# A change to a kernel

A Trainium2 kernel in raw Bass. Each change is traced through the code before it is run; then its result is given, and at the end why.

## The inputs

From the reference program:

~~~python
D_MODEL = 1024
BATCH = 1
SEQ = 512
DEPTH = 2
GRID_W = 64
CTX_LEN = 256
N_MIXERS = 3
CHUNK = 64
CONV_K = 3
Q_BLOCK = 128
ROPE_BASE = 10000.0
EPS = 1e-6
ADA_CHUNKS = 6
GDN_HEADS = 8
GDN_HEAD_K = 128
GDN_HEAD_V = 128
GDN_KW = GDN_HEADS * GDN_HEAD_K
GDN_VW = GDN_HEADS * GDN_HEAD_V
GDN_IN = 2 * GDN_KW + 2 * GDN_VW + 4 * GDN_HEADS
SSD_INNER = 2 * D_MODEL
SSD_HEAD_DIM = 64
SSD_HEADS = SSD_INNER // SSD_HEAD_DIM
SSD_GROUPS = 8
SSD_STATE = 128
SSD_GN = SSD_GROUPS * SSD_STATE
SSD_CONV_CH = SSD_INNER + 2 * SSD_GN
SSD_IN = SSD_INNER + SSD_CONV_CH + 2 * SSD_HEADS
MLA_HEADS = 16
MLA_NOPE = 64
MLA_ROPE = 32
MLA_V = 64
MLA_Q_RANK = 768
MLA_KV_RANK = 256
MLA_IN = MLA_Q_RANK + MLA_KV_RANK + MLA_ROPE
N_EXPERTS = 16
EXPERT_FF = 1024
EC_CAPACITY = 2
F32 = jnp.float32
DEPTH_2 = 1
SSM_WIDTH = D_MODEL // 2
SSM_GROUP = 16
SSM_GROUPS = SSM_WIDTH // SSM_GROUP
SSM_STATE = 64
DT_MIN = 1e-3
DT_MAX = 1e-1
CONV_CH = D_MODEL // 2
HEAD_DIM = 64
N_KV_HEADS = 2
def setup_inputs(seed=0):
    out = dict(first_inputs(seed))
    for name, value in second_inputs(seed + 1).items():
        if name != "x":
            out[name + "_2"] = value
    return out
def setup_inputs(seed=0):
    import zlib
    import numpy as np
    out = dict(_drawn_inputs(seed))
    spreads = {}
    factors = {'norm2_g': 2.678,
     'gdn_norm_g': 3.623,
     'ssd_conv_b': 4.507,
     'ssd_d': 3.591,
     'ssd_norm_g': 2.787,
     'mix_norm_g_2': 2.871,
     'ssm_lam_re_2': 200.0,
     'q_norm_g_2': 25.196,
     'k_norm_g_2': 29.177,
     'cmp_pe_2': 12.184,
     'ffn_norm_g_2': 12.97,
     'ssm_lam_im_2': 38.728,
     'ssm_b_re_2': 52.136,
     'ssm_b_im_2': 51.456,
     'ssm_c_re_2': 52.352,
     'ssm_c_im_2': 51.784,
     'ssm_log_dt_2': 41.296}
    for name, (base, spread) in spreads.items():
        noise = np.random.default_rng([zlib.crc32(name.encode()), seed]).standard_normal(out[name].shape)
        drawn = base * np.exp(spread * noise) if base else spread * noise
        out[name] = jnp.asarray(drawn.astype(out[name].dtype))
    for name, factor in factors.items():
        out[name] = (out[name] * factor).astype(out[name].dtype)
    return out
~~~

## The kernel

This version passes the check below. Parts that the changes do not touch are left out, as marked.

~~~python
from contextlib import ExitStack
import numpy as np
import concourse.bass as bass
from concourse import mybir
F32 = mybir.dt.float32
F32R = mybir.dt.float32r
ALU = mybir.AluOpType
ACT = mybir.ActivationFunctionType
AX = mybir.AxisListType
P = 128
D = 1024
KD = D // P
CTX, SEQ = 256, 512
# ... lines 14 to 38 left out
NCMP, CMPB = SEQ // 32, 32
WU, WCB, WCC, WCX, WQ = 0, 512, 1024, 1536, 2048
WKC, WVC, WKS, WVS, WKW, WVW, WNG, WMG = 2560, 2688, 2816, 2944, 3072, 3200, 3328, 3352
NST = 16
TURN = 6.2831850
GP_PRE, GP_CONV, GP_ACT, R_IN, GO = 48, 24, 48, 24, 8
HALF = dict(ssd=12, ssd_z=12 + 2 * SG, conv=20 + 2 * SG, mix=22 + 2 * SG, ffn=26 + 2 * SG)
JOBS = SEQ // P * NH * 2
# ... lines 47 to 52 stand in the diff
CHUNK = KD * CW
RING = 6
NARROW = 3
NEG = -1e30
# ... lines 57 to 84 left out
def weight_plan():
# ... lines 86 to 114 left out
    for part, pairs in enumerate(FF_PARTS):
# ... lines 116 to 122 left out
USED = {item: n + 1 for n, item in enumerate(PLAN)}
# ... lines 124 to 149 left out
    def do(self, ins, sem=None):
        sem = sem or self.steps
        self.count[sem.name] = self.count.get(sem.name, 0) + 1
        self.last = (sem, self.count[sem.name])
        ins.then_inc(sem, 1)
    def settle(self):
        self.eng.wait_ge(*self.last)
class Signals:
    def __init__(self, new):
# ... lines 159 to 161 left out
        self.vec_steps = new("vec_steps")
        self.act_steps = new("act_steps")
        self.pool_steps = new("pool_steps")
        self.w_used = new("w_used")
# ... lines 166 to 289 left out
        self.s5_b = new("s5_b")
        self.s5_w = new("s5_w")
        self.s5_x = new("s5_x")
        self.s5_y = new("s5_y")
        self.s5_yd = new("s5_yd")
        self.s5_gelu = new("s5_gelu")
        self.s5_u = new("s5_u")
        self.cv_cc = new("cv_cc")
        self.cv_out = new("cv_out")
# ... lines 299 to 305 left out
class States:
    def __init__(self, new):
        self.zr, self.zi = new(), new()
        self.wr, self.wi = new(), new()
        self.xr, self.xi = new(), new()
# ... lines 311 to 313 left out
def build(nc, A):
    with ExitStack() as stack:
        s = Signals(lambda name: stack.enter_context(nc.semaphore(name)))
        w_ready = s.w_ready
        with nc.sbuf_tensor("arena", [P, ARENA], F32) as arena:
            pass
        top = [0]
# ... lines 321 to 327 left out
        def carve(*shape):
            n = int(np.prod(shape))
            a = arena[:, top[0]:top[0] + n]
# ... lines 331 to 337 left out
        ps = stack.enter_context(nc.psum_tensor("ps", [P, 8, 512], F32))
        RT = carve(KD, N)
# ... lines 340 to 368 left out
        S = [carve(HG, P) for _ in range(2)]
# ... lines 370 to 393 left out
        tenth = [RT.rearrange("p a b -> p (a b)")[:, x * HG * P:(x + 1) * HG * P].rearrange("p (a b) -> p a b", a=HG) for x in range(12)]
        rX, rA = tenth[0:6], tenth[6:12]
        top[0] = gend - 4 * NT * 16
# ... lines 397 to 400 left out
        top[0] = g1
# ... lines 402 to 407 left out
        top[0] = arow_at
        arow = carve(2, 2 * CW)
        top[0] = gend
        arow_gdn = carve(2 * CW)
        top[0] = base
# ... lines 413 to 436 left out
        def rounded(name, *shape):
            top[0] += -top[0] % 8
            n = int(np.prod(shape))
# ... lines 440 to 445 left out
        top[0] = ARENA - N - EB * CAPX - 2 * NE - 4 * 8
# ... lines 447 to 453 left out
        top[0] = base + KD * NE * SLOTS
# ... lines 455 to 462 left out
        top[0] = base
# ... lines 464 to 467 left out
        ng = carve(4, 3 * NH)
        kcm = carve(NCMP)
        vcm = carve(P)
        hidc = carve(2, 4, NCMP)
# ... lines 472 to 477 stand in the diff
        asum = carve(96)
        anm = carve(96)
        mixed = carve(KD, SEQ)
        PTb = [mixed[:, 2 * x:2 * x + 2, :].rearrange("p a b -> p (a b)").rearrange("p (k x q) -> p k x q", x=2, q=P) for x in range(2)]
# ... lines 482 to 486 left out
        uT = carve(4, SEQ)
        yg = uT
        ycv = carve(4, SEQ)
        Pb = [(uT, ycv)[x // 2][:, 2 * (x % 2):2 * (x % 2) + 2, :] for x in range(4)]
        Ec, Es = carve(4, SEQ), carve(4, SEQ)
        Bbd = carve(2, 4, P)
        Cbd = carve(2, NST, 32)
        braw, craw = carve(2, 4, 64), carve(2, NST, 16)
        parb, parc = gs1[:, 0, 0, 0:2], gs1[:, 0, 0, 2:4]
        sk, ck, fk, fr = carve(9, NST), carve(9, NST), carve(9, NST), carve(9, NST)
        dt5, r5, f5, nr5, ni5, kr5, ki5, t5, den5 = (carve(NST) for _ in range(9))
# ... lines 498 to 503 stand in the diff
        mact = [kC, vC]
        mt1, mt2 = braw.rearrange("p a b c -> p (a b c)"), craw.rearrange("p a b c -> p (a b c)")
        top[0] = base + KD * N + 6 * N
# ... lines 507 to 515 left out
        f = arena[:, leading_at + 4 * CHUNK:leading_at + 6 * CHUNK].rearrange("p (a b) -> p a b", a=8)
# ... lines 517 to 519 left out
        top[0] = base + KD * N
# ... lines 521 to 536 left out
        s_tmp = arena[:, top[0]:top[0] + NT * 2 * SH].rearrange("p (t h) -> p t h", t=NT)
# ... lines 538 to 557 left out
        top[0] = g0
# ... lines 559 to 642 left out
        def lead(t, half):
            if half == 0:
                return [(0, 4, h_lead[0][:, :, t, :])]
            return [(0, KD - 5, h_lead[1][:, :, t, :]), (KD - 5, 1, h_lead_last[:, :, t, :])]
        def slot_view(slot, shape):
            n = int(np.prod(shape))
# ... lines 649 to 686 left out
        def row_parts(l, e):
            j = e % EB
            x = [(0, slice(CAPX * (j % 2), CAPX * (j % 2) + CAPX), slice(CAPX * h, CAPX * h + CAPX), slice(512 * h, 512 * h + 512)) for h in range(2)]
            c = [(1, slice(CAPC * j, CAPC * j + CAPC), slice(CAPC * q, CAPC * q + CAPC), slice(CW * q, CW * q + CW)) for q in range(4)]
            return x + (c if l == 0 else [])
        LAST_GATE = (2, 0)
        HIDDEN = [(slice(0, 512), 0, 1), (slice(512, 512 + CW), 2, 3)]
# ... lines 694 to 713 left out
        def _(sp):
# ... lines 715 to 728 left out
            def low_blocks(hg):
                for p in range(PAIRS):
# ... lines 731 to 741 left out
                    for u in range(2):
                        for j in range(HG):
                            for x, name in enumerate(("low_u", "low_t")):
# ... lines 745 to 754 left out
            for item in PLAN:
                if item == ADA[2][0]:
                    sp.wait_ge(s.const_in, 16)
                    sp.dma_start(RT, A["tokens"]).then_inc(s.const_in, 16)
                for hg in range(GH // HG):
                    if item == FIRST_OUT[hg]:
                        low_blocks(hg)
                    if item == RECUR_AT[hg]:
                        sp.wait_ge(s.r_o, 2 * PAIRS * (hg + 1))
                        sp.dma_start(RT, A["spill"] if hg else A["tokens"]).then_inc(s.rt_back, 16)
                if item == SPILL_AT:
                    sp.wait_ge(s.resid, 16)
                    sp.dma_start(A["spill"], RT).then_inc(s.spilled, 16)
# ... lines 768 to 774 left out
                if item == ("sx", 0):
                    sp.wait_ge(s.sc_free, 32)
                    sp.dma_start(A["spill"][:, :, CTX:N], RT[:, :, CTX:N]).then_inc(s.spilled, 16)
                if item == BACK_AT:
                    sp.wait_ge(s.w_used, USED[("sz", SI // CW - 1)])
                    sp.dma_start(RT[:, :, CTX:N], A["spill"][:, :, CTX:N]).then_inc(s.rt_back, 16)
            for m in range(KD):
                sp.wait_ge(s.resid, RES_SSD + KD * len(FF_PARTS) + m + 1)
                sp.dma_start(A["out"][m], RT[:, m, CTX:N]).then_inc(s.out_done, 16)
            sp.wait_ge(s.out_done, 16 * KD)
        @block.gpsimd
        def _(pool):
# ... lines 787 to 803 left out
            for d in range(2):
                for x, l in enumerate(LEVELS):
# ... lines 806 to 814 left out
            def low_inverse(n):
                block = lambda x, rows_: x[rows_, :].rearrange("p (r c) -> p r c", c=LOW)
                both, second = slice(0, 64), slice(32, 64)
# ... lines 818 to 847 left out
            def rest_tokens(l):
                tiles = list(range(XT0 if l else 0, NT))
                for i, (t, half) in enumerate([(t, half) for t in tiles for half in range(2)]):
                    pool.wait_ge(s.ht_lead, 12 * l + i + 1)
                    for first, count, high in lead(t, half):
                        at = (4 * half + first) * P
                        g.do(pool.tensor_tensor(h_lo[t][:, at:at + count * P].rearrange("p (m c) -> p m c", c=P),
# ... lines 855 to 877 left out
            def tables(b):
                if b >= 2:
                    pool.wait_ge(s.s5_x, 2 * b - 2)
# ... lines 881 to 900 left out
        def _(pe):
# ... lines 902 to 1211 left out
            def route(l):
# ... lines 1213 to 1224 left out
                def turn(i):
                    t, half = tiles[i // 2], i % 2
# ... lines 1227 to 1279 left out
            def experts(l):
# ... lines 1281 to 1350 left out
                def scatter(q):
                    pe.wait_ge(s.e_spot, SPOTS[l] * (q + 1) - 1 + SPOTS[0] * EB * l)
                    pe.wait_ge(s.e_ylo, NE * l + EB * (q + 1))
                    for m in range(KD):
                        if m >= 2:
                            pe.wait_ge(s.sc_free, acc + KD * q + m - 1)
                        for b in range(2):
                            for half, y in enumerate((Yxhi, Yxlo)):
                                mm = pe.matmul(ps[:, 6 + m % 2, :], y[:, b, m * P:(m + 1) * P], spot_x[:, b, :],
                                               start=(b == 0 and half == 0), stop=(b == 1 and half == 1))
                        if l == 0:
                            for half, y in enumerate((Ychi, Yclo)):
                                mm = pe.matmul(ps[:, 4 + m % 2, 0:CTX], y[:, m * P:(m + 1) * P], spot_c, start=(half == 0), stop=(half == 1))
# ... lines 1364 to 1392 left out
            def ssd_scalars():
                pe.wait_ge(s.tl_step, 2)
                for t in range(NT):
                    for d in range(2):
                        o = slice(64 * t + 32 * d, 64 * t + 32 * d + 32)
# ... lines 1398 to 1400 left out
                for st in range(4):
                    for d in range(2):
                        for half in range(2):
                            q = 64 * d + 32 * half
# ... lines 1405 to 1423 left out
            def ssd_tile(g, i, part):
# ... lines 1425 to 1438 left out
                if part == 0 or i < 3:
                    mm = split_product(ps[:, 4 + 2 * (i % 2) + part, 0:nn], item, state.w, slice(m * P, (m + 1) * P), slice(c0, c0 + nn), g == i == part == 0)
                    if part == (1 if i < 3 else 0):
                        mm.then_inc(s.w_used if i % 2 else s.half_done, 1)
            def ssd_tokens(g):
# ... lines 1444 to 1448 left out
                for t in range(NT):
                    if t >= 4:
                        pe.wait_ge(s.str_out, NT * g + t - 3)
                    c = slice(t * P, (t + 1) * P)
# ... lines 1453 to 1457 left out
            def ssd_scores(g, st):
# ... lines 1459 to 1461 left out
                for d in range(2):
                    cx = slice((CHUNK_OF[d][st] - XT0) * P, (CHUNK_OF[d][st] - XT0 + 1) * P)
# ... lines 1464 to 1525 left out
            def product(out, w, cols_, x, tiles, before=None):
                (wh, wl), (xh, xl) = w, x
                for k in range(tiles):
                    if before:
                        before(k)
                    for n, (a, b) in enumerate(((wh, xh), (wh, xl), (wl, xh))):
# ... lines 1532 to 1534 left out
            def ssd_out():
# ... lines 1536 to 1541 left out
                for i in range(16):
# ... lines 1543 to 1547 left out
                    mm = split_product(ps[:, i % 4, :], item, w, slice((i % 2) * P, (i % 2 + 1) * P), slice(CTX, N))
# ... lines 1549 to 1553 left out
                for m in range(KD):
# ... lines 1555 to 1558 left out
                    product(ps[:, m % 2, :], w, slice(0, P), (y_hi, y_lo), SI // P, split_ready).then_inc(s.w_used, 1)
# ... lines 1560 to 1572 left out
            def project2(w, banks, n=P):
                for i, bank in enumerate(banks):
# ... lines 1575 to 1632 left out
            def attention():
# ... lines 1634 to 1636 left out
                kv = lambda h: slice(HD * (h // 4), HD * (h // 4) + HD)
                for u in range(4 * NH):
                    qt, h = u // NH, u % NH // 2 + 4 * (u % 2)
                    at = NCMP * (4 * qt + h % 4)
                    mm = pe.matmul(ps[:, (7, 4)[h // 4], at:at + NCMP], qT[kv(h), h % 4, qt * P:(qt + 1) * P], kcm[kv(h), :], start=True, stop=True)
                mm.then_inc(s.ao_mm, 1)
                pe.matmul(ps[:, 6, 0:P], cRep, vcm[0:NCMP, :], start=True, stop=True).then_inc(s.ao_mm, 1)
                def scores(n):
# ... lines 1645 to 1647 left out
                    for x in range(2):
                        r = slice(HD * x, HD * x + HD)
                        mm = pe.matmul(ps[:, 2 * (n % 2) + x, 0:nk], qT[r, j, qt * P:(qt + 1) * P], (kS, kW)[b][r, 0:nk], start=True, stop=True)
                    mm.then_inc(s.at_s, 1)
                def turned(n):
                    pe.wait_ge(s.at_o, n + 1)
                    for c, blocks_ in turns_of(n):
                        if c >= 2:
                            pe.wait_ge(s.at_c, c - 1)
                        for y, kb in enumerate(blocks_):
# ... lines 1658 to 1667 left out
                def values(n):
# ... lines 1669 to 1671 left out
                    for c, blocks_ in turns_of(n):
                        pe.wait_ge(s.at_c, c + 1)
                        for kb in blocks_:
                            for x in range(2):
                                r = slice(HD * x, HD * x + HD)
# ... lines 1677 to 1688 left out
                        turned(n - 2)
                    if n >= 3:
                        values(n - 3)
            def s5_input():
# ... lines 1693 to 1716 stand in the diff
                if x == 2 and i >= 1:
                    pe.wait_ge(s.cv_cc, i)
                for k in range(KD):
                    mm = pe.matmul(ps[:, (3 * i + x) % 5, :], w[:, k, (i % 2) * P:(i % 2 + 1) * P], h2[:, k, :], start=(k == 0), stop=(k == KD - 1))
# ... lines 1721 to 1727 stand in the diff
                if x < 2:
                    project2(take(("mg", 1 + x, m)), [bank]).then_inc(s.w_used, 1)
                else:
                    w, src = take((("cvo", "nso")[x - 2], m)), (ycv, oA)[x - 2]
# ... lines 1732 to 1734 left out
            def branches():
                for u in range(UNITS):
# ... lines 1737 to 1740 left out
                        n = 3
                    else:
                        tile = lambda x: mix_tile(u - 4, x)
                        n = 4
# ... lines 1745 to 1752 stand in the diff
                        if u % 2:
# ... lines 1754 to 1769 stand in the diff
                            mm = pe.matmul(ps[:, b + 1 + x, :], w[:, 4 * x + k, :], yg[:, k, :], start=(k == 0), stop=(k == 3))
                    mm.then_inc(s.w_used, 1)
                pe.wait_ge(s.mg_mix, 2 * KD)
# ... lines 1773 to 1781 left out
            def ffn():
                for part, pairs in enumerate(FF_PARTS):
                    for n in pairs:
                        w = take_halves(("fg", n)), take_halves(("fu", n))
                        for x in range(2):
# ... lines 1787 to 1789 left out
                            for b in range(2):
# ... lines 1791 to 1794 left out
                                mm = product(ps[:, 2 * (i % 2) + b, :], w[b], slice(x * P, (x + 1) * P), (h2_hi, h2_lo), KD, split_ready)
# ... lines 1796 to 1800 left out
                    for m in range(KD):
# ... lines 1802 to 1804 left out
                        product(ps[:, 4 + m % 2, :], take_halves(("fd", part, m)), slice(0, P), (f_hi, f_lo), 2 * len(pairs)).then_inc(s.w_used, 1)
# ... lines 1806 to 1821 left out
        def _(act):
            a = Lane(act, s.act_steps)
            def norm(call, sets, layer=None, which=None):
                for k in range(KD):
# ... lines 1826 to 1828 left out
                    a.do(act.activation(nsqb[k % 4][:, c0:c1], RT[:, k, c0:c1], ACT.Square), s.nsq)
                act.wait_ge(s.nsq_sum, KD * call + KD)
                for j, (c0, nn, _) in enumerate(sets):
# ... lines 1832 to 1838 left out
                for k in range(KD):
                    for j, (c0, nn, v) in enumerate(sets):
# ... lines 1841 to 1853 left out
            def ada_row(b):
# ... lines 1855 to 1859 left out
                a.do(act.activation(ada_row_of(b), ps[:, ada_banks(b)[0], :], ACT.Copy), s.ada_row)
# ... lines 1861 to 1865 left out
            a.do(act.activation(tail[:, CTX:N], ps[0:4 * GH, 4, :], ACT.Copy))
            a.do(act.activation(tail[:, 0:CTX], ps[0:4 * GH, 5, 0:CTX], ACT.Copy), s.tl_in)
# ... lines 1868 to 1875 left out
            def gdn_scalars():
# ... lines 1877 to 1879 left out
                a.do(act.activation(rows0[:, 0:512], ps[:, 4, :], ACT.Copy), s.tl_rows)
                a.do(act.activation(rows0[:, 512:768], ps[:, 5, 0:256], ACT.Copy), s.tl_rows)
            def project(hg):
                for i in range(14):
                    if i < 12:
# ... lines 1885 to 1891 left out
                        a.do(act.activation(p[:, 1 + CTX + 1:1 + CTX + 1 + SEQ], ps[:, 2 * (i % 2), :], ACT.Copy), s.gp_pre)
                        a.do(act.activation(p[:, 1:1 + CTX], ps[:, 2 * (i % 2) + 1, 0:CTX], ACT.Copy), s.gp_pre)
# ... lines 1894 to 1915 left out
            def recurrence(hg):
# ... lines 1917 to 1920 left out
                halves_ = lambda u: (slice(64 * u, 64 * u + 64), slice(64 - 64 * u, 128 - 64 * u))
# ... lines 1922 to 1933 left out
                for p in range(PAIRS):
# ... lines 1935 to 1938 left out
                    for u in units:
                        one, two = halves_(u)
                        act.wait_ge(s.r_y, 2 * (3 * n + 2) + u + 1)
                        a.do(act.activation(rY[u][two, :, one], ps[two, own(p, u), 0:64 * HG].rearrange("p (j c) -> p j c", j=HG), ACT.Copy), s.r_u)
                    for u in units:
                        one, two = halves_(u)
                        act.wait_ge(s.r_tu, 2 * (3 * n + 2) + u + 1)
                        a.do(act.activation(rU[2 * (p % 2) + u][one, :, two], ps[one, own(p, u) + 1, 0:64 * HG].rearrange("p (j c) -> p j c", j=HG),
                                            ACT.Copy, scale=-1.0), s.r_u)
                    for u in units:
                        act.wait_ge(s.r_w, 2 * n + u + 1)
                        a.do(act.activation(flat(rX[2 * (p % 3) + u]), ps[:, own(p, u), :], ACT.Copy, scale=-1.0), s.r_nw)
# ... lines 1951 to 1953 left out
                    for u in units:
                        act.wait_ge(s.r_vn, 2 * n + u + 1)
                        a.do(act.activation(flat(vB[u]), ps[:, own(p, u) + 1, :], ACT.Copy), s.r_vnc)
            def gdn_out(hg):
                act.wait_ge(s.r_state, 12 * hg + 12)
                for j in range(HG):
# ... lines 1960 to 1966 left out
                    for b, (c0, nn, _) in enumerate((XSET, CSET)):
# ... lines 1968 to 1974 left out
                    for b, (c0, nn, _) in enumerate((XSET, CSET)):
# ... lines 1976 to 1983 left out
            def route(l):
                tiles = list(range(XT0 if l else 0, NT))
                act.wait_ge(s.lg_mm, 2 * l + 1)
                for c0, nn, vec in MSETS[l]:
                    a.do(act.activation(rk[0:NE, c0:c0 + nn], ps[0:NE, (2, 4)[vec], 0:nn], ACT.Copy), s.sm_exp if vec or l else None)
# ... lines 1989 to 1992 left out
                for i, (t, half) in enumerate([(t, half) for t in tiles for half in range(2)]):
# ... lines 1994 to 1996 left out
                    a.do(act.activation(turned_h[:, i % 8, :], ps[:, 6 + i % 2, :], ACT.Copy))
                    for first, count, high in lead(t, half):
                        a.do(act.activation(high, ps[:, 6 + i % 2, first * P:(first + count) * P].rearrange("p (m c) -> p m c", c=P), ACT.Copy),
# ... lines 2000 to 2004 left out
                for m in range(KD):
                    for b in ((2, 0, 1) if l == 0 else (0, 1)):
                        act.wait_ge(s.ga_mm, i + 1)
                        bank = ps[:, (i - (0, 24)[l]) % 4, :]
                        if b < 2:
                            a.do(act.activation(xs[:, m, 8 * b:8 * b + 8, 0:CAPX], bank.rearrange("p (e c) -> p e c", c=CAPX), ACT.Copy), s.ga_copied)
                        else:
                            a.do(act.activation(xs[:, m, :, CAPX:ns], bank.rearrange("p (e c) -> p e c", c=CAPC), ACT.Copy), s.ga_copied)
                        i += 1
            def experts(l):
# ... lines 2015 to 2020 left out
                def turned_hidden(e):
                    act.wait_ge(s.e_turn, NE * l + e + 1)
                    for x, (to, rows_) in enumerate(turned_views(l)):
                        a.do(act.activation(to, rows_, ACT.Copy), s.e_ht if x == len(MSETS[l]) - 1 else None)
                def lead_rows(e):
# ... lines 2026 to 2028 left out
                    for which, to, at, c in row_parts(l, e):
                        high = (Yxhi[to, e % EB // 2, c], Ychi[to, c])[which]
                        a.do(act.activation(high, ps[at, 4 + which, 0:c.stop - c.start], ACT.Copy), s.e_yhi if c.stop == D and which == len(MSETS[l]) - 1 else None)
# ... lines 2032 to 2043 left out
            def ssd_scalars():
# ... lines 2045 to 2055 left out
                a.do(act.activation(s_rows0, ps[:, 1, :], ACT.Copy), s.tl_rows)
            def chunk_lead(item):
# ... lines 2058 to 2061 left out
                a.do(act.activation(high, slot_view(place(item), shape_of(item)), ACT.Copy), s.w_lead)
            def ssd_copy(g, i):
# ... lines 2064 to 2070 left out
                a.do(act.activation(p[:, CTX + 2:N + 2], ps[:, b, :], ACT.Copy), s.gp_pre)
                if i < 3:
                    a.do(act.activation(p[:, 1:CTX + 1], ps[:, b + 1, 0:CTX], ACT.Copy), s.gp_pre)
# ... lines 2074 to 2082 left out
            def ssd_tokens(g):
                if g in ADA_SSD:
                    ada_row(ADA_SSD[g])
                for t in range(NT):
                    act.wait_ge(s.str_mm, NT * g + t + 1)
                    a.do(act.activation(s_xtok[g % 2][:, t, :], ps[:, 4 + t % 4, 0:2 * P], ACT.Copy))
                    a.do(act.activation(s_Btok[g % 2][:, t, :], ps[:, 4 + t % 4, 2 * P:3 * P], ACT.Copy), s.str_out)
# ... lines 2090 to 2125 left out
            def ssd_out():
                for n in range(2):
                    chunk_lead(("sz", n))
                for i in range(17):
# ... lines 2130 to 2139 left out
                    if i >= 1:
# ... lines 2141 to 2145 left out
                        a.do(act.activation(yT[:, j, :], yT[:, j, :], ACT.Copy, scale=col("snorm", j)), s.sz_n)
# ... lines 2147 to 2159 left out
            def values():
                for n in range(3):
                    act.wait_ge(s.w_used, USED[("bv", n)])
                    if n < 2:
                        a.do(act.activation(vS[:, n, :, :].rearrange("p a b -> p (a b)"), ps[:, n, :], ACT.Copy), s.bv_out)
                    else:
                        a.do(act.activation(ng.rearrange("p a b -> p (a b)"), ps[:, n, 0:4 * 3 * NH], ACT.Sigmoid), s.bv_out)
            def queries_keys():
# ... lines 2168 to 2178 left out
                for i in range(4):
                    a.do(act.activation(dst[i], ps[:, i, :], ACT.Copy), s.bq_copy)
# ... lines 2181 to 2183 left out
                for n in range(4):
                    act.wait_ge(s.w_used, USED[("bk", n)])
                    if n < 2:
                        a.do(act.activation(dst[4 + n], ps[:, 4 + n, :], ACT.Copy), s.bq_copy)
                    else:
                        tokens = ps[:, 4 + n, :].rearrange("p (n two) -> p two n", two=2)
                        for kv in range(2):
                            for par in range(2):
                                a.do(act.activation((kC, vC)[n - 2][HD * par:HD * par + HD, CW * kv:CW * kv + CW], tokens[HD * kv:HD * kv + HD, par, :], ACT.Copy),
# ... lines 2193 to 2198 left out
            def compress():
# ... lines 2200 to 2202 left out
                for which in range(2):
                    act.wait_ge(s.bc_sum, which + 1)
                    a.do(act.activation(hidc[:, which, :, :].rearrange("p a b -> p (a b)"), ps[:, 6 + which, 0:4 * NCMP], ACT.Copy), s.bc_act)
                act.wait_ge(s.w_used, USED[("c2",)])
                a.do(act.activation(kcm, ps[:, 0, 0:NCMP], ACT.Copy), s.bc_act)
                a.do(act.activation(vcm[0:NCMP, :], ps[0:NCMP, 1, 0:P], ACT.Copy), s.bc_act)
# ... lines 2209 to 2213 left out
            def attention():
                act.wait_ge(s.bc_vec, 4)
                a.do(act.activation(cP, cP, ACT.Exp), s.bc_act)
                for n in range(UNITS2 + 3):
                    if n < UNITS2:
# ... lines 2219 to 2222 left out
                        for x in range(2):
                            c = slice(2 * n + x, 2 * n + x + 1)
                            a.do(act.activation(Pb[n % 4][:, x, 0:nk], ps[:, 2 * (n % 2) + x, 0:nk], ACT.Exp, bias=anm[:, c], accum_out=asum[:, c]), s.at_e if x else None)
                    if n == 1:
                        act.wait_ge(s.ao_mm, 3)
                        a.do(act.activation(cPT, ps[:, 7, :], ACT.Copy), s.bc_act)
                    if 2 <= n < UNITS2 + 2:
# ... lines 2230 to 2232 left out
                        for c, blocks_ in turns_of(m):
                            act.wait_ge(s.at_t, c + 1)
                            k0, k1 = blocks_[0], blocks_[-1] + 1
                            a.do(act.activation(PTb[m % 2][:, k0:k1].rearrange("p k x q -> p (k x q)"), ps[:, 4 + c % 2, 0:2 * P * (k1 - k0)], ACT.Copy), s.at_c)
                    if n >= 10 and n % 8 == 2:
                        qt = n // 8 - 1
                        act.wait_ge(s.at_v, 8 * (qt + 1))
                        a.do(act.activation(oA[:, :, qt * P:(qt + 1) * P], ps[:, 6 + qt % 2, :].rearrange("p (c q) -> p c q", c=4), ACT.Copy), s.ao_copy)
            def s5_prepare():
                act.dma_start(braw, A["s5b"].rearrange("x p a b -> p x a b")).then_inc(s.router_in, 16)
                act.dma_start(craw, A["s5c"].rearrange("x p a b -> p x a b")).then_inc(s.router_in, 16)
                a.do(act.activation(dt5, col("logdt", 0, NST), ACT.Exp), s.s5_act)
                act.wait_ge(s.s5_ang, 1)
                a.do(act.activation(r5, t5, ACT.Exp), s.s5_act)
                act.wait_ge(s.s5_ang, 2)
                a.do(act.activation(sk, fk, ACT.Sin, scale=TURN), s.s5_act)
                a.do(act.activation(ck, fr, ACT.Sin, scale=TURN), s.s5_act)
            def s5_input():
# ... lines 2251 to 2256 stand in the diff
                        act.wait_ge(s.w_used, USED[("cb", i // 2)])
                    else:
                        act.wait_ge(s.half_done, HALF["conv"] + i // 2 + 1)
                    if i:
                        act.wait_ge(s.cv_out, i)
                    a.do(act.activation(ccs, ps[:, (3 * i) % 5, :], ACT.Copy), s.cv_cc)
# ... lines 2263 to 2268 left out
            def mix():
                for t in range(4):
                    act.wait_ge(s.s5_yd, t + 1)
                    a.do(act.activation(yg[:, t, :], yg[:, t, :], ACT.Gelu_apprx_tanh), s.s5_gelu)
                for m in range(KD):
                    b = 3 * (m % 2)
                    for x, item in enumerate([("mg", 0, m), ("glu", m)]):
# ... lines 2276 to 2304 left out
        def _(dve):
# ... lines 2306 to 2318 left out
            def norm(call, sets, gain, dst):
                dve.wait_ge(s.nrt, nrt0[call] + len(sets))
                for j, (c0, nn, _) in enumerate(sets):
                    v.do(dve.reciprocal(nrsb[:, c0:c0 + nn], nrtb[:, c0:c0 + nn]))
                v.settle()
                for k in range(KD):
                    if call == 0 and k == 2:
                        ada_out(2)
                    for j, (c0, nn, vec) in enumerate(sets):
                        v.do(dve.scalar_tensor_tensor(out=dst[:, k, c0:c0 + nn], in0=RT[:, k, c0:c0 + nn],
# ... lines 2329 to 2410 left out
            def recurrence(hg):
# ... lines 2412 to 2417 left out
                cs = lambda p, u: slice(tile(p, u) * P, tile(p, u) * P + P)
                last = lambda u: (P - 1, 0)[u]
                def table(dst, kinds, p, sem):
                    r = slice(0, 32 * kinds)
# ... lines 2422 to 2447 left out
                def views(x):
                    b = 1 << LEVELS[x]
                    half = lambda y, odd: y.rearrange("p j (n two b) -> p (j n) two b", two=2, b=b)[:, :, odd, :]
# ... lines 2451 to 2453 left out
                    return half, bank, part, block
                def level_y(p, u, x):
                    n, (half, bank, part, block) = hg * PAIRS + p, views(x)
                    dve.wait_ge(s.r_y, 2 * (3 * n + x) + u + 1)
                    v.do(dve.tensor_tensor(part(rY[u], u), part(g3(own(p, u)), u), block(u), ALU.mult), s.r_ym)
                def level_update(p, u, x):
                    n, (half, bank, part, block) = hg * PAIRS + p, views(x)
                    z = 2 * (p % 2) + u
                    dve.wait_ge(s.r_tu, 2 * (3 * n + x) + u + 1)
                    v.do(dve.tensor_tensor(half(rT[z], u), half(rT[z], u), bank(own(p, u) + 1, u), ALU.subtract))
                    v.do(dve.scalar_tensor_tensor(out=half(rU[z], 1 - u), in0=bank(own(p, u), 1 - u), scalar=rmask[:, u, x:x + 1],
                                                  in1=half(rU[z], 1 - u), op0=ALU.mult, op1=ALU.add), s.r_l)
# ... lines 2466 to 2540 left out
            def gdn_out(hg):
# ... lines 2542 to 2553 left out
                for m in range(KD):
# ... lines 2555 to 2559 left out
                    for b, (c0, nn, vec) in enumerate((XSET, CSET)):
                        x = RT[:, m, c0:c0 + nn]
# ... lines 2562 to 2569 left out
            def route(l):
# ... lines 2571 to 2575 left out
                both = slice(0, CROWS + NE if l == 0 else NE)
# ... lines 2577 to 2590 left out
                for c0, nn, vec in MSETS[l]:
                    rows_ = slice(CROWS * vec, CROWS * vec + NE)
                    v.do(dve.tensor_copy(w[rows_, 0:nn], ps[0:NE, (2, 4)[vec], 0:nn]))
                v.settle()
                for n in range(CAPX // 8):
                    if n == 2:
                        ada_out(ADA_ROUTE[l])
                    rows_ = both if n < CAPC // 8 else slice(0, NE)
# ... lines 2599 to 2757 left out
            def ssd_step(g, st):
                tile = [CHUNK_OF[d][st] for d in range(2)]
                hs = [slice(32 * d + SR * g, 32 * d + SR * g + SR) for d in range(2)]
                nx, ns = 4 * g + st - 2, 5 * g + st
                xt = [s_xtok[g % 2][:, t, :].rearrange("p (r c) -> p r c", r=SR) for t in tile]
                if st >= 2:
# ... lines 2764 to 2768 left out
                    for d in range(2):
                        cx = slice((tile[d] - XT0) * P, (tile[d] - XT0 + 1) * P)
# ... lines 2771 to 2826 left out
            def ssd_out():
# ... lines 2828 to 2854 left out
                for m in range(KD):
# ... lines 2856 to 2860 left out
                    x = RT[:, m, CTX:N]
# ... lines 2862 to 2871 left out
            def norm2(call, gain, dst):
# ... lines 2873 to 2875 left out
                for k in range(KD):
                    v.do(dve.scalar_tensor_tensor(out=dst(k), in0=RT[:, k, CTX:N], scalar=col(gain, k), in1=nrsb[:, CTX:N],
                                                  op0=ALU.mult, op1=ALU.mult), s.nstt)
            def tt(out, a_, b_, op, sem=None):
                v.do(dve.tensor_tensor(out, a_, b_, op), sem)
# ... lines 2881 to 2885 left out
            def s5_prepare():
                re, im = col("lamre", 0, NST), col("lamim", 0, NST)
# ... lines 2888 to 2891 left out
                ts(f5, f5, 1.0 / (2.0 * np.pi), ALU.mult)
# ... lines 2893 to 2940 left out
                kr = kr5.unsqueeze(2).to_broadcast([P, NST, 16])
                ki = ki5.unsqueeze(2).to_broadcast([P, NST, 16])
# ... lines 2943 to 2947 left out
                for x in range(2):
                    blocks(Bbd[:, x, :, :].rearrange("p t (two c) -> p t two c", two=2), braw[:, x, :, :], parb)
                for x, (f1, f2) in enumerate(((kr, ki), (ki, kr))):
# ... lines 2951 to 2959 left out
                    blocks(Cbd[:, x, :, :].rearrange("p t (two c) -> p t two c", two=2), c1t, parc)
# ... lines 2961 to 3043 left out
            def s5_step(st):
                z = S5
                if st < NST:
                    c, si = Ec[:, st % 4, :], Es[:, st % 4, :]
                    if st % 2 == 0:
                        dve.wait_ge(s.s5_tab, st // 2 + 1)
                    dve.wait_ge(s.s5_b, st + 1)
                    br, bi = ps[:, 5, :], ps[:, 6, :]
                    v.settle()
                    tt(z.t1, br, c, ALU.mult)
                    tt(z.t2, bi, si, ALU.mult)
                    tt(z.t3, bi, c, ALU.mult)
                    tt(z.t4, br, si, ALU.mult, s.s5_w)
                    v.settle()
                    tt(z.zr, z.t1, z.t2, ALU.add)
                    tt(z.zi, z.t3, z.t4, ALU.subtract)
                    v.settle()
                    r = r5[:, st:st + 1].to_broadcast([P, SEQ])
                    v.do(dve.tensor_tensor_scan(z.wr, r, z.zr, 0.0, ALU.mult, ALU.add))
                    v.do(dve.tensor_tensor_scan(z.wi, r, z.zi, 0.0, ALU.mult, ALU.add))
                    v.settle()
                    tt(z.t1, z.wr, c, ALU.mult)
                    tt(z.t2, z.wi, si, ALU.mult)
                    tt(z.t3, z.wr, si, ALU.mult)
                    tt(z.t4, z.wi, c, ALU.mult)
                    v.settle()
# ... lines 3070 to 3076 stand in the diff
                    v.do(dve.scalar_tensor_tensor(out=yg[:, t, :], in0=uT[:, t, :], scalar=col("ssmd", t), in1=ps[:, 7, :],
                                                  op0=ALU.mult, op1=ALU.add), s.s5_yd)
            def conv_unit(i):
                dve.wait_ge(s.cv_cc, i + 1)
# ... lines 3081 to 3090 left out
                tt(ycv[:, i, :], cvt, bank(2), ALU.mult, s.cv_out)
            def mix_unit(m):
# ... lines 3093 to 3095 left out
                v.settle()
                tt(mt1, mact[0], bank(2), ALU.mult)
                tt(mt2, mact[1], bank(3), ALU.mult)
                v.settle()
# ... lines 3100 to 3113 stand in the diff
                    dve.wait_ge(s.mg_act, 2 * KD + 2 * m + 2)
                    v.settle()
                    tt(mt1, mact[1], ps[:, b + 1, :], ALU.mult)
                    v.settle()
# ... lines 3118 to 3120 left out
                for m in range(KD):
# ... lines 3122 to 3125 left out
                    x = RT[:, m, CTX:N]
                    tt(x, x, ps[:, m % 2, :], ALU.add, s.resid)
            units = [[x for x in FFN if x[0] != "fd" and x[1] == n] if kind else [("fd", part, n)]
                     for part, pairs in enumerate(FF_PARTS) for kind, over_ in ((1, pairs), (0, range(KD))) for n in over_]
# ... lines 3130 to 3136 left out
            def ffn():
# ... lines 3138 to 3140 left out
                for u, unit in enumerate(units):
                    if u + 1 < len(units):
                        split_unit(u + 1)
                    if unit[0][0] == "fd":
                        _, part, m = unit[0]
                        dve.wait_ge(s.w_used, USED[unit[0]])
                        x = RT[:, m, CTX:N]
# ... lines 3148 to 3157 left out
            norm2(4, "final", lambda k: RT[:, k, CTX:N])
# ... lines 3159 to 3170 left out
def pack_cols(i):
    def chan(a, lead=()):
        a = np.asarray(a)
        n = a.shape[-1] // P
        a = a.reshape(a.shape[:-1] + (n, P))
        return np.moveaxis(a, -1, 0)
    def row(a):
        a = np.asarray(a).reshape(1, -1)
        return np.broadcast_to(a, (P, a.shape[1]))
    c2 = np.stack([np.asarray(i["c"])[0], np.asarray(i["c_ctx"])])
    cols = dict(
        cvec=np.pad(np.moveaxis(chan(c2), 1, 2), ((0, 0), (0, 0), (0, 30))),
        ada_b=chan(i["ada_b"]), norm1=chan(i["norm1_g"]), norm2=chan(i["norm2_g"]),
        final=chan(i["final_norm_g"]), mixn=chan(i["mix_norm_g_2"][0]), ffnn=chan(i["ffn_norm_g_2"][0]),
        gconv=np.moveaxis(chan(i["gdn_conv_w"][0]), 1, 2), galog=row(i["gdn_a_log"]), gdtb=row(i["gdn_dt_bias"]),
        gnorm=chan(i["gdn_norm_g"][0]),
        sconv=np.moveaxis(chan(i["ssd_conv_w"][0]), 1, 2), sconvb=chan(i["ssd_conv_b"][0]),
        salog=row(i["ssd_a_log"]), sdtb=row(i["ssd_dt_bias"]),
        sd=chan(np.repeat(np.asarray(i["ssd_d"][0]), SP_)), snorm=chan(i["ssd_norm_g"][0]),
    )
    g = lambda a: np.asarray(a)[0].reshape(16, P).T
    cols.update(
        lamre=g(i["ssm_lam_re_2"]), lamim=g(i["ssm_lam_im_2"]),
        logdt=np.repeat(np.asarray(i["ssm_log_dt_2"])[0], 64).reshape(16, P).T,
        ssmd=chan(i["ssm_d_2"][0]), conv2=np.moveaxis(chan(i["conv_w_2"][0]), 1, 2),
        qn=np.concatenate([np.asarray(i["q_norm_g_2"])[0]] * 2)[:, None],
        kn=np.concatenate([np.asarray(i["k_norm_g_2"])[0]] * 2, axis=1).T,
        pe=np.asarray(i["cmp_pe_2"])[0].reshape(2, CMPB // 2, P).transpose(2, 0, 1),
    )
    out = np.empty((P, NCOLS), np.float32)
    for k, (a, w) in AT.items():
        out[:, a:a + w] = np.asarray(cols[k]).reshape(P, w)
    return out
WEIGHTS = ["ada_w", "router_w", "moe_w_gate", "moe_w_up", "moe_w_down", "gdn_w_in", "gdn_w_out", "ssd_w_in",
           "ssd_w_out", "w_in_2", "ssm_w_glu_2", "conv_w_out_2", "cmp_w1_2", "cmp_w2_2", "nsa_w_o_2", "w_out_2",
           "ffn_w_gate_up_2", "ffn_w_down_2"]
def lay_out(inputs):
# ... lines 3208 to 3213 stand in the diff
        a = np.asarray(inputs[n])
        if n == "ssd_w_in":
            a = a[0].reshape(KD, P, -1).transpose(1, 0, 2)
            wide = lambda x: x.reshape(P, KD, -1, CW).transpose(2, 0, 1, 3)
            b, c = (a[:, :, 2 * SI + SG * P * x:2 * SI + SG * P * (x + 1)].reshape(P, KD, SG, P) for x in range(2))
            parts = dict(x=wide(a[:, :, SI:2 * SI]), z=wide(a[:, :, 0:SI]), tail=a[:, :, 6144:6208],
                         bc=np.concatenate([b, c], axis=3).transpose(2, 0, 1, 3))
            arrays.update({"ssd_w_" + k: np.ascontiguousarray(x) for k, x in parts.items()})
# ... lines 3222 to 3228 left out
        arrays[n] = np.ascontiguousarray(a)
    return arrays
def kernel(**inputs):
    import concourse.bacc as bacc
    from concourse.bass_utils import run_bass_kernel_spmd
    arrays = {n: np.ascontiguousarray(a) for n, a in lay_out(inputs).items()}
# ... lines 3235 to 3242 left out
    return np.ascontiguousarray(np.asarray(got).reshape(D, SEQ).T)[None]
~~~

## The check

Each version is built for the chip and then run in the instruction-level simulator with its race detector on. The run must end, and the outputs must be finite and agree with the reference within bounds. A version can fail by a data race, a semaphore race, a deadlock, NaN or inf, wrong values, a read of memory that it has not written, or a refusal by the build. The simulator fills memory that was never written with NaN and refuses most reads of bytes that still belong to an earlier tile. The race detector takes semaphore waits and drains, with what follows from them, as order. Queue order serves between TensorE's matmuls and transposes, except in the row-tile case below; on another engine it does not order a compute instruction's write after an earlier compute instruction's read, whatever the distance. It also counts as data races, when nothing orders them, two engines on one PSUM bank and 32-partition quadrant, reads included; two matmuls from different row tiles of one tiling mode into one bank and quadrant; and two Pool instructions in which different Q7 cores both read or both write the same 16 partitions, the cores being counted from each operand's start partition. A wait on an engine's compute instruction covers its earlier compute instructions. Most reads of SBUF or PSUM bytes last written under another tensor's name are refused, padding included.

## Change 1, to the kernel above

~~~diff
--- before.py
+++ after.py
@@ -47,6 +47,8 @@
 UNITS2 = JOBS // 2
 H2 = SI // P
 UNITS = 4 + KD
+STEP_AT = {(u, half): None for u in range(UNITS) for half in range(2) if half == 0 or (u >= 4 and u % 2 == 0) or u == UNITS - 1}
+STEP_AT = {at: st for st, at in enumerate(STEP_AT)}
 ROUND = 12582912.0
 ARENA = 53200
 CW = 256
@@ -472,6 +474,7 @@
         cmask = carve(4, NCMP)
         ones64 = carve(P)
         qg = gs1[:, 0, 0, 4:5]
+        btmp_at = top[0]
         btmp = carve(4 * SEQ)
         bsq = [btmp[:, x * SEQ:(x + 1) * SEQ] for x in range(2)]
         brt = [btmp[:, (2 + x) * SEQ:(3 + x) * SEQ] for x in range(2)]
@@ -498,6 +501,8 @@
         c1t, c2t = carve(NST, 16), carve(NST, 16)
         S5 = States(lambda: carve(SEQ))
         S5.t1, S5.t2 = kS, kW
+        S5.xis = [S5.xi, arena[:, btmp_at + 3 * SEQ + 2:btmp_at + 4 * SEQ + 2]]
+        u_rolled = [RT[:, 2 * t:2 * t + 2, 0:CTX] for t in range(4)]
         S5.t3, S5.t4 = (vS[:, i].rearrange("p a b -> p (a b)") for i in range(2))
         pt1, pt2 = carve(2, CW), carve(2, CW)
         ccs, cvt, zpad = btmp[:, 0:SEQ], btmp[:, SEQ:2 * SEQ], btmp[:, 2 * SEQ:3 * SEQ + 2]
@@ -1693,24 +1698,30 @@
                 pe.wait_ge(s.ao_copy, 4)
                 for n in range(2):
                     project2(take(("bu", n)), [2 * n, 2 * n + 1]).then_inc(s.w_used, 1)
-                pe.wait_ge(s.s5_u, 4)
+                pe.wait_ge(s.s5_u, 3)
                 pe.wait_ge(s.s5_ang, 3)
             def s5_step(st):
                 if st < NST:
                     q = slice(32 * (st % 4), 32 * (st % 4) + 32)
                     if st:
                         pe.wait_ge(s.s5_w, st)
-                    for x in range(2):
-                        mm = pe.matmul(ps[:, 5 + x, :], Bbd[q, x, st // 4, :], uT[q, st // 4, :], start=True, stop=True)
-                    mm.then_inc(s.s5_b, 1)
+                    rolled = 32 * ((st + 2) % 4)
+                    if st == 0:
+                        pe.wait_ge(s.s5_u, 12)
+                    pe.matmul(ps[:, 5, :], Bbd[q, 0, st // 4, :], uT[q, st // 4, :], start=True, stop=True)
+                    pe.matmul(ps[:, 6, :], Bbd[rolled:rolled + 32, 1, st // 4, :], u_rolled[st // 4][rolled:rolled + 32, :, :],
+                              start=True, stop=True).then_inc(s.s5_b, 1)
                 if st >= 1:
                     j = st - 1
                     q = slice(32 * (j % 4), 32 * (j % 4) + 32)
                     pe.wait_ge(s.s5_x, st)
                     if j % 4 == 0 and j:
                         pe.wait_ge(s.s5_yd, j // 4)
-                    pe.matmul(ps[q, 7, :], Cbd[:, 0, j, :], S5.xr, start=True, stop=False)
-                    pe.matmul(ps[q, 7, :], Cbd[:, 1, j, :], S5.xi, start=False, stop=True).then_inc(s.s5_y, 1)
+                    mm = pe.matmul(ps[q, 7, :], Cbd[:, 0, j, :], S5.xr, start=True, stop=False)
+                    for i in ((), (j - 1,), (j - 1,), (j - 1, j))[j % 4]:
+                        r = slice(32 * (i % 4), 32 * (i % 4) + 32)
+                        mm = pe.matmul(ps[r, 7, :], Cbd[:, 1, i, :], S5.xis[i % 2], start=False, stop=True)
+                    mm.then_inc(s.s5_y, 1)
             def conv_tile(i, x, w):
                 if x == 0 and i >= 2:
                     pe.wait_ge(s.cv_out, i - 1)
@@ -1721,7 +1732,7 @@
                 return mm
             def mix_tile(m, x):
                 if m == 0:
-                    pe.wait_ge(*((s.cv_out, 3), (s.cv_out, 3), (s.cv_cc, 4), (s.cv_out, 4))[x])
+                    pe.wait_ge(s.cv_out, (3, 3, 4, 4)[x])
                 elif x == 1:
                     pe.wait_ge(s.mg_mix, m)
                 bank = (12 + 4 * m + x) % 5
@@ -1745,8 +1756,7 @@
                     mm = tile(0)
                     if n == 4:
                         tile(1)
-                    if 2 * u <= NST:
-                        s5_step(2 * u)
+                    s5_step(STEP_AT[u, 0])
                     for x in range(n - 2, n):
                         mm = tile(x)
                     if n == 3:
@@ -1754,16 +1764,17 @@
                             mm.then_inc(s.w_used, 3)
                         else:
                             mm.then_inc(s.half_done, 1)
-                    if 2 * u + 1 <= NST:
-                        s5_step(2 * u + 1)
+                    if (u, 1) in STEP_AT:
+                        s5_step(STEP_AT[u, 1])
             def mix():
-                pe.wait_ge(s.s5_gelu, 4)
                 pe.wait_ge(s.mg_mix, KD)
                 for m in range(KD):
                     if m >= 2:
                         pe.wait_ge(s.mg_mix, KD + m - 1)
                     b = 3 * (m % 2)
                     project2(take(("mg", 0, m)), [b]).then_inc(s.w_used, 1)
+                    if m == 0:
+                        pe.wait_ge(s.s5_gelu, 4)
                     w = take(("glu", m))
                     for x in range(2):
                         for k in range(4):
@@ -2251,6 +2262,8 @@
                 for t in range(4):
                     act.wait_ge(s.w_used, USED[("bu", t // 2)])
                     a.do(act.activation(uT[:, t, :], ps[:, t, :], ACT.Copy), s.s5_u)
+                    for r in (0, 64):
+                        a.do(act.activation(u_rolled[t][r:r + 64], ps[64 - r:128 - r, t, :].rearrange("p (a b) -> p a b", a=2), ACT.Copy), s.s5_u)
             def branches():
                 for i in range(4):
                     if i % 2:
@@ -3070,7 +3083,7 @@
                     if st:
                         dve.wait_ge(s.s5_y, st)
                     tt(z.xr, z.t1, z.t2, ALU.subtract)
-                    tt(z.xi, z.t3, z.t4, ALU.add, s.s5_x)
+                    tt(z.xis[st % 2], z.t3, z.t4, ALU.add, s.s5_x)
                 if st % 4 == 0 and st:
                     t = st // 4 - 1
                     dve.wait_ge(s.s5_y, st)
@@ -3100,14 +3113,13 @@
                 tt(mixed[:, m, :], mt1, mt2, ALU.add, s.mg_mix)
             def branches():
                 for u in range(UNITS):
-                    if 2 * u <= NST:
-                        s5_step(2 * u)
+                    s5_step(STEP_AT[u, 0])
                     if u < 4:
                         conv_unit(u)
                     else:
                         mix_unit(u - 4)
-                    if 2 * u + 1 <= NST:
-                        s5_step(2 * u + 1)
+                    if (u, 1) in STEP_AT:
+                        s5_step(STEP_AT[u, 1])
             def mix():
                 for m in range(KD):
                     b = 3 * (m % 2)
@@ -3208,6 +3220,7 @@
     tokens = np.concatenate([np.asarray(inputs["ctx"])[0], np.asarray(inputs["x"])[0]])
     pair = lambda a: np.asarray(a)[0]
     s5b = np.stack([pair(inputs[n]).transpose(0, 2, 1).reshape(4, P, 64).transpose(1, 0, 2) for n in ("ssm_b_re_2", "ssm_b_im_2")])
+    s5b[1] = np.roll(s5b[1], 64, axis=0)
     s5c = np.stack([pair(inputs[n]).transpose(0, 2, 1).reshape(NST, P, 16).transpose(1, 0, 2) for n in ("ssm_c_re_2", "ssm_c_im_2")])
     arrays = {"s5b": s5b, "s5c": s5c, "tokens": np.ascontiguousarray(tokens.T.reshape(KD, P, N).transpose(1, 0, 2)), "cols": pack_cols(inputs)}
     for n in WEIGHTS:
~~~

### Trace

1. The diff, hunk by hunk.
 - `STEP_AT` maps (unit, half) to an S5 step number.
 - `btmp_at` records an arena offset.
 - `S5.xis` adds a second imaginary-state buffer; `u_rolled` views `RT[:, 2t:2t+2, 0:CTX]`.
 - PE `s5_input` waits `s5_u` 3, not 4.
 - PE `s5_step` feeds bank 6 from a row tile two quadrants away, waits `s5_u` 12 at step 0, and defers some xi products in bank 7.
 - `mix_tile` at m=0 waits only on `cv_out`.
 - PE and DVE `branches` use `STEP_AT`.
 - PE `mix` moves the `s5_gelu` wait below the first projection.
 - ACT adds two half copies per t, each incrementing `s5_u`.
 - DVE writes `xis[st % 2]`.
 - Host: `s5b[1]` is rolled by 64 partitions.

2. Does `STEP_AT` give exactly steps 0..16? Units 0..3 have half 0: steps 0..3. Then (4,0)=4, (4,1)=5, (5,0)=6, (6,0)=7, (6,1)=8, (7,0)=9, (8,0)=10, (8,1)=11, (9,0)=12, (10,0)=13, (10,1)=14, (11,0)=15, (11,1)=16. That is 17 places for NST+1 calls, and every (u,0) exists. PE and DVE use the same table.

3. `xis[1]` is arena `btmp_at+1538` to `+2050`. `zpad` is btmp 1024 to 1538 exclusive, so they meet without overlap; `ccs` and `cvt` lie below. The buffer runs two words past btmp's 2048, into `asum[0:2]`. Are those live? `asum` receives the `accum_out` of attention's Exp; `s5_input` on PE starts after `ao_copy` 4, and the first `xis[1]` write is DVE step 1, behind `s5_b` 2. The sums are spent by then, and DVE has settled many times since. `brt[1]` belongs to the query/key norms, also earlier. All 512 words are written before PE reads them.

4. Rolled operand. Host: new[p] = old[(p-64)%128] on axis 0 of `s5b[1]`, shape [P,4,64]. For st=0, q is 0..31 and `rolled` is 64..95, where the row holds old 0..31. For st=3, q=96..127 and rolled=32..63: (32-64)%128=96. Right. Does `blocks` with `parb` spoil it? The block diagonal alternates over 16-channel groups in 32 partitions, and 64 is a multiple of 32, so the parity is kept. The visible kr/ki scaling applies to C, not to Bbd, so it needs no roll.

5. ACT copies: r=0 puts ps 64..127 in partitions 0..63; r=64 puts ps 0..63 in 64..127. So channel p sits at (p+64)%128, matching step 4. Shapes are [64,2,256] on both sides, reads from PSUM, F32 writes to SBUF. The moving operand [32,2,256] has 512 columns, one bank. lhsT and rhs both begin at `rolled`, a legal 32-aligned row position.

6. Is `RT[:, :, 0:CTX]` free? In this block the printed accesses to RT take `CTX:N`, among them `norm2`, residual adds and output DMA. The SSD spill also takes only `CTX:N`, so the context columns are already abandoned there. Whether an omitted carve aliases them is not printed. Nothing printed writes them after ACT.

7. Counts of `s5_u`: t=0 gives 1,2,3; t=3 ends at 12. At `s5_u` 3 every ACT read of bank 0 is done. PE then runs only `tile(0)` of unit 0, bank (3*0+0)%5=0, while ACT may still read banks 1..3. The next PE work is `s5_step(0)`, which waits 12 before reading uT or u_rolled, and tiles 1,2 (banks 1,2) follow it. Unit 1 uses 3,4,0, also later. The lowered wait is safe.

8. Row tiles: bank 5 takes row tile q, bank 6 row tile rolled, never one bank together. Step st+1 writes both banks from other row tiles; does anything order them? `pe.wait_ge(s.s5_w, st)` passes only after DVE's four products have read step st-1's outputs. The `s5_b` increment is on the second matmul; the Trainium skill's TensorE page says MATMULs complete in program order, so it covers bank 5 too.

9. Bank 7, j=0: xr0 only, quadrant 0, count 1. j=1: xr1 in quadrant 1, xi0 with `xis[0]` in quadrant 0. j=2: xr2, xi1. j=3: xr3, xi2, xi3, count 4. j=15 ends with 14 and 15. Does a later `start=True` destroy quadrant 0's open sum? The skill's PSUM page limits the clear to the bank times the quadrants written, and each output here is one quadrant, so xi0 accumulates on xr0.

10. Reuse of xis: DVE step st overwrites `xis[st%2]`, which holds xi of st-2. PE reads that at j=st-1 at the latest, and DVE has waited `s5_y` st, the count after j=st-1. For st=2, xi0 is read at j=1 and count 2 is awaited. xr has the same guard. At st=4, DVE waits `s5_y` 4, so xi2 and xi3 are in before bank 7 is read; PE's xr4 waits `s5_yd` 1. No bank 7 write can meet that read.

11. Slower stepping and `mix_tile`. At unit 4 PE step 4 awaits only `s5_w` 4 and `s5_x` 4, both from DVE before `conv_unit(3)`. So tile x=2, reading `ycv`, would lack an order on `ycv[3]`; the new wait `cv_out` 4 supplies it. x=0,1 use banks 2,3, covered by `cv_out` 3. x=3 uses bank 0, read by conv_unit(3), covered by 4. m=1, x=0 uses bank 1, also covered.

12. Can these waits cycle? DVE runs conv_unit(3) before step 4, needing only unit 3's tiles. At unit 5 PE tile 1 awaits `mg_mix` 1; DVE does step 4, mix_unit(0), then step 5, and mix_unit(0) needs tiles issued before PE step 5. Unit 11: PE step 15, tiles 2,3, step 16; DVE step 15, mix_unit(7), step 16. Table b awaits `s5_x` 2b-2, step st-2 or earlier. No cycle appears.

13. `mix`: `mg_mix` 8 frees banks 0..4, and the first project2 writes bank 0 and reads h2. `s5_gelu` 4 precedes the first read of yg. m=1's bank 5 comes after gelu, hence after step 16. ACT applies gelu before it awaits that projection, and gelu needs `s5_yd` only, which PE step 16 feeds before `mix`.

14. Weighing: no fault followed from any step. The riskiest new access is the deferred read of `xis`, closed by `dve.wait_ge(s.s5_y, st)`; next is the early bank 0 write, closed by `s5_u` 3. The remaining risk is an omitted alias of RT's context columns or an omitted `s5_u` waiter. The forecast is a pass.

Verdict before the run: it passes the check (chance of passing: 85 in 100).

### Result

The version passed the check. It also gave the right result on a Trainium2 chip.

## Why change 1 passed

A near version failed with a data race:

~~~text
RaceCondition: Single-core race (core 0)
READ(arena) without proper synchronization with prior op WRITE(arena) which is DVE instruction #2367, but this READ is only synchronized with DVE instructions through #2362.
Prior Instruction I-26526 : DVE TensorTensor wait:S[vec_steps]>=1126 out=[dt.float32@arena_set+40192:[[53200, 128], [1, 512]]] in=[dt.float32@arena_set+30784:[[53200, 128], [1, 512]], dt.float32@ps_set+512:[[4096, 128], [1, 512]]] op=AluOpType.mult  update:S[cv_out]++1
[cut]
~~~

From that version to this one:

~~~diff
--- before.py
+++ after.py
@@ -1733,5 +1733,5 @@
             def mix_tile(m, x):
                 if m == 0:
-                    pe.wait_ge(*((s.cv_out, 3), (s.cv_out, 3), (s.cv_cc, 4), (s.cv_out, 4))[x])
+                    pe.wait_ge(s.cv_out, (3, 3, 4, 4)[x])
                 elif x == 1:
                     pe.wait_ge(s.mg_mix, m)
~~~

The change slows the S5 stepping, and that removes an ordering which the convolution branch had by accident. In the passing kernel, DVE ran step 7 after `conv_unit(3)`. PE step 8 waited for `s5_x` 8, so the `cvo` product at m=0, x=2, found all of `ycv` written although it waited only for `(s.cv_cc, 4)`, an ACT copy. With `STEP_AT`, unit 4 starts with step 4. PE then waits for `s5_x` 4, which DVE step 3 raises before `conv_unit(3)`.

The line that keeps the new version right is `pe.wait_ge(s.cv_out, (3, 3, 4, 4)[x])`. The near version has the old tuple. Its message names a DVE TensorTensor mult that updates `cv_out` and reads `ps_set+512`, bank 1. That is (3·3+2)%5, so the write is `tt(ycv[:, i, :], cvt, bank(2), ALU.mult, s.cv_out)` at i=3. The message does not print the reader; likely it is the k=3 matmul of the `cvo` product at m=0. It is ordered only through #2362, likely the `s5_x` 4 increment, while the write is #2367.

The rule comes from the check: a read needs a wait or an explicit drain that covers the write, and `cv_cc` 4 says nothing of DVE's later write.

The trace in hindsight. Step 11 decided it: it found that `s5_x` 4 precedes `conv_unit(3)` and that `cv_out` 4 supplies the order on `ycv[3]`. The near version's race confirms this. The final weighing ranks the `xis` reuse and the early bank 0 write as riskier, though the run ties the danger to step 11's place. 

Step 6 rested on left-out carves for the context columns of RT, and step 4 partly on the unprinted body of `blocks`. The pass settles both doubts for the simulator, and the right result on the chip agrees. No left-out `s5_u` waiter, the doubt named in the last step, caused a failure either. Versions without the guards in steps 7, 8 and 10 are not run.

To carry over. When steps of one chain move later in an interleaved loop, list which other buffers their waits had covered by engine order, and check that each reader, such as the `cvo` product of `ycv`, still has a wait that covers its producer's write.
